# A change to a kernel

A Trainium2 kernel in Tile for eight cores. Each change is traced through the code before it is run; then its result is given, and at the end why.

## The inputs

From the reference program:

~~~python
D_MODEL = 1024
BATCH = 1
SEQ = 2048
DEPTH = 1
HEAD_DIM = 64
RET_WIDTH = D_MODEL // 4
RET_HEADS = RET_WIDTH // HEAD_DIM
RET_CHUNK = 128
CONV_WIDTH = D_MODEL // 4
CONV_K = 3
NSA_WIDTH = D_MODEL // 2
NSA_HEADS = NSA_WIDTH // HEAD_DIM
NSA_KV_GROUPS = 2
NSA_HPG = NSA_HEADS // NSA_KV_GROUPS
NSA_KV_WIDTH = NSA_KV_GROUPS * HEAD_DIM
CMP_LEN = 32
CMP_STRIDE = 16
SLC_LEN = 64
SLC_TOPK = 8
SLC_QBLOCK = 32
WIN_LEN = 256
WIN_QBLOCK = 128
MIX_WIDTH = RET_WIDTH + CONV_WIDTH + NSA_WIDTH
D_FF = 4 * D_MODEL
XPOS_BASE = 10000.0
EPS = 1e-6
NEG_INF = -1e30
FORCE_BONUS = 1e4
IN_WIDTHS = (RET_WIDTH,) * 4 + (CONV_WIDTH,) * 3 + (NSA_WIDTH,) + (NSA_KV_WIDTH,) * 6 + (3 * NSA_HEADS,)
IN_WIDTH = sum(IN_WIDTHS)
kernel_name = 'hybrid_retnet_shortconv_nsa_block'
_drawn_inputs = setup_float32
def setup_float32(seed: int = 0) -> dict:
    key = jax.random.key(0)
    ks = jax.random.split(key, 18)
    f32 = jnp.float32
    def nrm(k, shape, scale):
        return jax.random.normal(k, shape, f32) * scale
    return {
        'x': nrm(ks[0], (BATCH, SEQ, D_MODEL), 1.0),
        'norm_mix': 1.0 + nrm(ks[1], (DEPTH, D_MODEL), 0.05),
        'w_in': nrm(ks[2], (DEPTH, D_MODEL, IN_WIDTH), D_MODEL ** -0.5),
        'conv_w': nrm(ks[3], (DEPTH, CONV_K, CONV_WIDTH), CONV_K ** -0.5),
        'nsa_q_norm': 1.0 + nrm(ks[4], (DEPTH, HEAD_DIM), 0.05),
        'nsa_k_norm': 1.0 + nrm(ks[5], (DEPTH, HEAD_DIM), 0.05),
        'cmp_pe_k': nrm(ks[6], (DEPTH, CMP_LEN, HEAD_DIM), 0.1),
        'cmp_w1_k': nrm(ks[7], (DEPTH, CMP_LEN * HEAD_DIM, HEAD_DIM), (CMP_LEN * HEAD_DIM) ** -0.5),
        'cmp_w2_k': nrm(ks[8], (DEPTH, HEAD_DIM, HEAD_DIM), HEAD_DIM ** -0.5),
        'cmp_pe_v': nrm(ks[9], (DEPTH, CMP_LEN, HEAD_DIM), 0.1),
        'cmp_w1_v': nrm(ks[10], (DEPTH, CMP_LEN * HEAD_DIM, HEAD_DIM), (CMP_LEN * HEAD_DIM) ** -0.5),
        'cmp_w2_v': nrm(ks[11], (DEPTH, HEAD_DIM, HEAD_DIM), HEAD_DIM ** -0.5),
        'w_out': nrm(ks[12], (DEPTH, MIX_WIDTH, D_MODEL), MIX_WIDTH ** -0.5),
        'norm_mlp': 1.0 + nrm(ks[13], (DEPTH, D_MODEL), 0.05),
        'w_up': nrm(ks[14], (DEPTH, D_MODEL, D_FF), D_MODEL ** -0.5),
        'w_down': nrm(ks[15], (DEPTH, D_FF, D_MODEL), D_FF ** -0.5),
    }
def setup_float32(seed=0):
    import zlib
    import numpy as np
    out = dict(_drawn_inputs(seed))
    spreads = {}
    factors = {'nsa_q_norm': 8.0, 'nsa_k_norm': 8.0, 'cmp_pe_k': 8.0, 'cmp_pe_v': 3.375}
    for name, (base, spread) in spreads.items():
        noise = np.random.default_rng([zlib.crc32(name.encode()), seed]).standard_normal(out[name].shape)
        drawn = base * np.exp(spread * noise) if base else spread * noise
        out[name] = jnp.asarray(drawn.astype(out[name].dtype))
    for name, factor in factors.items():
        out[name] = (out[name] * factor).astype(out[name].dtype)
    return out
def setup_inputs():
    return {k: jnp.asarray(v).astype(jnp.bfloat16) for k, v in setup_float32(0).items()}
~~~

## The kernel

This version passes the check below. Parts that the changes do not touch are left out, as marked.

~~~python
import numpy as np
import ml_dtypes
import concourse.bass as bass
import concourse.tile as tile
from concourse import mybir
F32 = mybir.dt.float32
BF = mybir.dt.bfloat16
FH = mybir.dt.float16
ALU = mybir.AluOpType
AF = mybir.ActivationFunctionType
AX = mybir.AxisListType
P = 128
EPS = 1e-6
NEG = -60000.0
GROUPS = [list(range(8))]
# ... lines 16 to 88 left out
def kernel(tc, ins, outs):
    nc = tc.nc
    V, S, G, T, SY = nc.vector, nc.scalar, nc.gpsimd, nc.tensor, nc.sync
    pid = nc.partition_id()
# ... lines 93 to 97 left out
    def rs_a(pool, ss, n, shape, newton=True):
        ln = pool.tile(list(shape), F32, name="rs_ln", tag="rs_ln%d" % shape[1])
        ms = pool.tile(list(shape), F32, name="rs_ms", tag="rs_ms%d" % shape[1])
        V.tensor_scalar(out=ms[:], in0=ss, scalar1=1.0 / n, scalar2=EPS, op0=ALU.mult, op1=ALU.add)
        S.activation(out=ln[:], in_=ms[:], func=AF.Ln)
        S.activation(out=ln[:], in_=ln[:], func=AF.Exp, scale=-0.5)
# ... lines 104 to 107 left out
        V.tensor_tensor(out=y2[:], in0=y[:], in1=y[:], op=ALU.mult)
        V.tensor_tensor(out=y2[:], in0=y2[:], in1=ms[:], op=ALU.mult)
        V.tensor_scalar(out=y2[:], in0=y2[:], scalar1=-0.5, scalar2=1.5, op0=ALU.mult, op1=ALU.add)
        V.tensor_tensor(out=out, in0=y[:], in1=y2[:], op=ALU.mult)
    with tc.sbuf_pool(name="cst", bufs=1) as cst, \
# ... lines 113 to 120 left out
        attp = att.__enter__()
        win = tc.sbuf_pool(name="win", bufs=1, side="right")
# ... lines 123 to 133 left out
        S.dma_start(out=idb[:], in_=tab["idb"][:, :])
        S.dma_start(out=gT[:], in_=ins["norm_mix"][0].rearrange("(k p) -> p k", p=P))
        SY.dma_start(out=xb[:, 0, :], in_=xd[bass.ds(offs[0], 128), :])
        SY.dma_start(out=xb[:, 1, :], in_=xd[bass.ds(offs[1], 128), :])
        SY.dma_start(out=wA[:], in_=wv[:, :, 2304:2560])
        S.dma_start(out=id32[:], in_=tab["id32"][:, :])
        SY.dma_start(out=xh[0:2, :], in_=xd[bass.ds(1918 - pid * 128, 2), :])
        SY.dma_start(out=xh[2:4, :], in_=xd[bass.ds((pid * 128 + 2046) % 2048, 2), :])
        SY.dma_start(out=wQ[:], in_=wv[:, :, 1792:2304])
        w1all = winp.tile([P, 2, 32, P], BF, name="w1all", tag="w1wc")
        pe_n = winp.tile([32, 2, 128], BF, name="pe_n")
        for i, nm in enumerate(("k", "v")):
            SY.dma_start(out=w1all[0:64, i, :, 0:64], in_=ins["cmp_w1_" + nm][0].rearrange("(p d) e -> d p e", d=64))
            for c in range(2):
                SY.dma_start(out=pe_n[:, i, c * 64:c * 64 + 64], in_=ins["cmp_pe_" + nm][0])
            G.memset(w1all[0:64, i, :, 64:128], 0.0)
            G.memset(w1all[64:128, i, :, 0:64], 0.0)
        w2b = attp.tile([P, 2, P], BF, name="w2b")
        w2f = attp.tile([P, 2, P], F32, name="w2f")
        V.memset(w2b[:], 0.0)
        hmask = winp.tile([P, 1], F32, name="hmask")
        SY.dma_start(out=wB[:], in_=wv[:, :, 2560:3096])
        id16 = cst.tile([P, P], FH, name="id16")
        SY.dma_start(out=id16[:], in_=tab["id16"][:, :])
        gq = attp.tile([64, 2], BF, name="gq")
        SY.dma_start(out=gq[:, 0:1], in_=ins["nsa_q_norm"].rearrange("a d -> d a"))
        SY.dma_start(out=gq[:, 1:2], in_=ins["nsa_k_norm"].rearrange("a d -> d a"))
        SY.dma_start(out=hmask[:], in_=tab["hmask"][bass.ds(pid * 128, 128), :])
        SY.dma_start(out=wR[:, :, 0:512], in_=wv[:, :, 256:768])
        xpos = winp.tile([P, 2, 2, 8, 32], F32, name="xpos")
        selt = attp.tile([P, 2, 64], F32, name="selt")
        cmpm = attp.tile([P, 2, 128], FH, name="cmpm")
        for s in range(2):
            SY.dma_start(out=xpos[:, s].rearrange("p a h d -> p (a h d)"), in_=tab["xpos"][bass.ds(offs[s], 128), :])
        SY.dma_start(out=wR[:, :, 512:768], in_=wv[:, :, 0:256])
        SY.dma_start(out=wR[:, :, 768:1024], in_=wv[:, :, 768:1024])
        for i, nm in enumerate(("k", "v")):
            for c in range(2):
                SY.dma_start(out=w2b[c * 64:c * 64 + 64, i, c * 64:c * 64 + 64], in_=ins["cmp_w2_" + nm][0])
        for s in range(2):
            SY.dma_start(out=cmpm[:, s, :], in_=tab["cmpm"][bass.ds(offs[s], 128), :])
        KSR = attp.tile([97, 16, 2, 128], FH, name="KSR")
        KSO = attp.tile([97, 2, 2, 128], FH, name="KSO")
        KWR = attp.tile([64, 12, 512], FH, name="KWR", tag="kwr")
        KWO = attp.tile([97, 2, 2, 128], FH, name="KWO")
        KWG = attp.tile([97, 2, 2, 2, 128], FH, name="KWG")
        VSO = attp.tile([P, 2, 2, 65], BF, name="VSO")
        VWO = attp.tile([P, 2, 2, 65], BF, name="VWO")
        VSR = attp.tile([P, 16, 2, 65], BF, name="VSR")
        VWR = attp.tile([P, 12, 260], BF, name="VWR", tag="vwr")
        VWG = attp.tile([P, 2, 2, 130], BF, name="VWG")
        STO = attp.tile([P, 256], BF, name="STO")
        STR = attp.tile([P, 8, 256], BF, name="STR")
        ABO = attp.tile([P, 64], F32, name="ABO")
# ... lines 188 to 194 stand in the diff
        SY.dma_start(out=KWGf[64:97, :], in_=tab["pen"][bass.ds(pid * 33, 33), :])
        SY.dma_start(out=QWf[64:96], in_=tab["qaug"][:, :])
        wmask = cst.tile([P, 384], FH, name="wmask")
        SY.dma_start(out=wmask[:], in_=tab["wmask"][:, :])
        m01 = cst.tile([P, P], F32, name="m01")
        SY.dma_start(out=m01[:], in_=tab["m01"][:, :])
        gdec = attp.tile([P, 2], F32, name="gdec")
        SY.dma_start(out=gdec[:], in_=tab["gdec"][:, :])
        cw = attp.tile([P, 2, 3], F32, name="cw")
        cwb = attp.tile([P, 2, 3], BF, name="cwb")
        for i in range(2):
            SY.dma_start(out=cwb[:, i, :], in_=ins["conv_w"][0][:, i * 128:(i + 1) * 128].rearrange("k c -> c k"))
        SY.dma_start(out=KSO[64:97].rearrange("p a b c -> p (a b c)"), in_=tab["kaug"][:, :])
        SY.dma_start(out=KSR[64:97].rearrange("p r g c -> p (r g c)"), in_=tab["eind"][:, :])
        for s in range(2):
            SY.dma_start(out=selt[:, s, :], in_=tab["sel"][bass.ds(offs[s], 128), :])
        mxb = attp.tile([P, 2, 11], F32, name="mxb")
        SY.dma_start(out=mxb[:].rearrange("p a b -> p (a b)"), in_=tab["mxb"][bass.ds(pid * 128, 128), :])
        vmask = attp.tile([P, 7, 2], F32, name="vmask")
        SY.dma_start(out=vmask[:].rearrange("p a b -> p (a b)"), in_=tab["vmask"][bass.ds(pid * 128, 128), :])
        gmT = cst.tile([P, 8], BF, name="gmT")
        SY.dma_start(out=gmT[:], in_=ins["norm_mlp"][0].rearrange("(k p) -> p k", p=P))
        mixT = cst.tile([P, 8, 256], BF, name="mixT")
        G.memset(KWR[:, 0:2, :], 0.0)
        G.memset(VWR[:, 0:2, :], 0.0)
        G.memset(VSO[:, :, :, 64:65], 1.0)
        G.memset(VWO[:, :, :, 64:65], 1.0)
        cctx = tc.collective(replica_groups=GROUPS, sems=6,
                             shared_outs=[ABR[:], KSR[0:64], VSR[:], KWR[:, 2:10, :], VWR[:, 2:10, :], STR[:]])
        cc = cctx.__enter__()
        sAB, sKS, sVS, sKW, sVW, sST = cc.sems
        def send(out, in_, sem, pat="R p f -> S p R f"):
            return cc.remote_dma_broadcast_einops(out, in_, remote_sem=sem, repeat=pat)
        def recv(sem, inc, out):
            cc.wait_inc(sem, inc, acquire=[out])
        ET = mybir.EngineType
        man = tc.manual_schedule(engines={ET.PE, ET.Pool, ET.DVE, ET.Activation})
        man.__enter__()
        ones = winp.tile([P, P], F32, name="ones")
        hTh = winp.tile([P, 8, 260], FH, name="hTh")
        hTl = winp.tile([P, 8, 256], FH, name="hTl")
# ... lines 236 to 243 left out
        for s in range(2):
            for hf in range(2):
                pt = PM(BF)
# ... lines 247 to 257 left out
        S.activation(out=sqj[0:4], in_=xh[:], func=AF.Square, accum_out=ss3[0:4, 2:3])
# ... lines 259 to 265 left out
        V.tensor_scalar(out=dg[0:4, 256:260], in0=id32[0:4, 0:4], scalar1=rs3[0:4, 2:3], scalar2=None, op0=ALU.mult)
# ... lines 267 to 273 left out
        prs = PM()
# ... lines 275 to 277 left out
        S.copy(out=rsb[:], in_=prs[:, 0:260])
        def proj(pp, w, c0, n, s, part=0, of=1):
# ... lines 280 to 285 left out
        V.tensor_tensor(out=kc32[:], in0=pk[:, 0:256], in1=rsb[:, 0:256], op=ALU.mult)
        S.copy(out=kcE[:, 0, 0:256], in_=kc32[:])
        V.tensor_tensor(out=vcE[:, 0:256], in0=pk[:, 512:768], in1=rsb[:, 0:256], op=ALU.mult)
        V.tensor_tensor(out=kcE[:, 1, 0:256], in0=kc32[:], in1=kcE[:, 0, 0:256], op=ALU.subtract)
# ... lines 290 to 295 left out
        S.copy(out=kcE[:, 0, 256:288], in_=ppe[:, 0:32])
        S.copy(out=vcE[:, 256:288], in_=ppe[:, 32:64])
# ... lines 298 to 314 left out
        V.tensor_copy(out=abl[:], in_=pv4[:, :, 1, :])
        V.tensor_tensor(out=abs_[:, 0:2, :], in0=pv4[:, :, 0, :], in1=abl[:], op=ALU.add)
        V.tensor_copy(out=abs_[:, 2:4, :], in_=pab[:, 72:108].rearrange("c (b h) -> c b h", b=2))
        V.tensor_copy(out=ABO[:].rearrange("p (a h) -> p a h", a=4), in_=abs_[:, :, 0:16])
        incAB = send(ABR[:], ABO[:], sAB)
        recv(sAB, incAB, ABR[:])
        wk = tc.sbuf_pool(name="wk", bufs=1)
# ... lines 322 to 331 left out
        V.tensor_tensor(out=hTh[:, :, 256:260], in0=pth[:, 0:32].rearrange("p (k t) -> p k t", k=8),
                        in1=gT[:].unsqueeze(2).broadcast_to([P, 8, 4]), op=ALU.mult)
# ... lines 334 to 344 left out
        gcol = attp.tile([64, 1], F32, name="gcol")
        V.tensor_scalar(out=gcol[:], in0=gq[:, 0:1], scalar1=0.125, scalar2=None, op0=ALU.mult)
        V.tensor_tensor(out=gcol[:], in0=gcol[:], in1=gq[:, 1:2], op=ALU.mult)
        rs2b = winp.tile([P, 260], F32, name="rs2b", tag="dg")
        V.tensor_tensor(out=rs2b[:], in0=rsb[:], in1=rsb[:], op=ALU.mult)
        V.tensor_scalar(out=rs2b[:, 258:260], in0=rs2b[:, 258:260], scalar1=hmask[:], scalar2=None, op0=ALU.mult)
# ... lines 351 to 358 left out
        V.tensor_scalar(out=ce[:], in0=cT[:], scalar1=-80.0, scalar2=None, op0=ALU.max)
        def sigm(t):
            S.activation(out=t, in_=t, func=AF.Exp, scale=-1.0)
            S.activation(out=t, in_=t, func=AF.Ln, bias=ones[:, 0:1])
            S.activation(out=t, in_=t, func=AF.Exp, scale=-1.0)
        sigm(ce[:])
        V.tensor_copy(out=w2f[:], in_=w2b[:])
        rq = winp.tile([P, 16], F32, name="rq")
        rs_b(winp, rq[:], stq)
        V.tensor_tensor(out=cT[:], in0=cT[:], in1=ce[:], op=ALU.mult)
        V.tensor_tensor(out=zq[:].rearrange("p s h d -> p (s h) d"), in0=zq[:].rearrange("p s h d -> p (s h) d"),
                        in1=rq[:].unsqueeze(2).broadcast_to([P, 16, 64]), op=ALU.mult)
        kn = winp.tile([P, 2, 4, 64], FH, name="kn", tag="kn")
# ... lines 372 to 374 left out
        def b_ev(s, pp):
            pv = pp.rearrange("p (a b c) -> p a b c", a=2, b=2)
            rs = rs3[:, s:s + 1]
            S.activation(out=sqk[:, s].rearrange("p (a g) d -> p a (g d)", a=2), in_=pv[:, :, 0, :], func=AF.Square, scale=rs)
            S.activation(out=zk[:, s].rearrange("p (a g) d -> p a (g d)", a=2), in_=pv[:, :, 0, :], func=AF.Copy, scale=rs)
            for a, vo in enumerate((VSO, VWO)):
                S.activation(out=vo[:, s, :, 0:64], in_=pv[:, a, 1, :].rearrange("p (g d) -> p g d", g=2), func=AF.Copy, scale=rs)
            V.reduce_sum(out=ssk[:, s * 4:s * 4 + 4], in_=sqk[:, s], axis=AX.X)
# ... lines 383 to 386 left out
        gts = attp.tile([P, 2, 24], F32, name="gts")
# ... lines 388 to 391 left out
        def k_out(s):
            pt = PM(FH)
            for i in range(4):
                T.transpose(pt[0:64, i * 128:(i + 1) * 128], kn[:, s, i, :], id16[:])
            S.copy(out=KWO[0:64, s].rearrange("p g k -> p (g k)"), in_=pt[0:64, 256:512])
            V.tensor_copy(out=KSO[0:64, s].rearrange("p g k -> p (g k)"), in_=pt[0:64, 0:256])
        def q_out(s):
            for g in range(2):
# ... lines 400 to 407 stand in the diff
        sg = attp.tile([P, 2, 256], F32, name="sg")
        def ret_mm(s, pr_, hf):
            proj(pr_[:, hf * 512:hf * 512 + 512], wR, hf * 512, 512, s)
        zzs, zgs = {}, {}
        def ret_e1(s, pr_):
            rs = rs3[:, s:s + 1]
            zz = winp.tile([P, 8, 64], F32, name="zz", bufs=4, tag="z2k")
            zzs[s] = zz
            S.activation(out=zz[:, 4:8, :].rearrange("p h d -> p (h d)"), in_=pr_[:, 0:256], func=AF.Copy, scale=rs)
            S.activation(out=zv[:, s, :], in_=pr_[:, 256:512], func=AF.Copy, scale=rs)
            S.activation(out=zz[:, 0:4, :].rearrange("p h d -> p (h d)"), in_=pr_[:, 512:768], func=AF.Copy, scale=rs)
            S.activation(out=sg[:, s, :], in_=pr_[:, 768:1024], func=AF.Copy, scale=rs)
        def ret_e2(s):
            zr = zzs[s][:].rearrange("p h (d two) -> p h d two", two=2)
            ko = kq[:, s].rearrange("p h (d two) -> p h d two", two=2)
            ca, sa = xpos[:, s, 0], xpos[:, s, 1]
            tt = winp.tile([P, 4, 8, 32], F32, name="tt", tag="wA")
            t1, t2, t3, t4 = (tt[:, i] for i in range(4))
            zgs[s] = winp.tile([P, 256], F32, name="zg", tag="kc32")
            G.tensor_scalar(out=zgs[s][:], in0=sg[:, s, :], scalar1=-80.0, scalar2=None, op0=ALU.max)
            G.tensor_tensor(out=t3, in0=zr[:, :, :, 1], in1=ca, op=ALU.mult)
            G.tensor_tensor(out=t4, in0=zr[:, :, :, 0], in1=sa, op=ALU.mult)
            G.tensor_tensor(out=ko[:, :, :, 1], in0=t3, in1=t4, op=ALU.add)
            V.tensor_tensor(out=t1, in0=zr[:, :, :, 0], in1=ca, op=ALU.mult)
            V.tensor_tensor(out=t2, in0=zr[:, :, :, 1], in1=sa, op=ALU.mult)
            V.tensor_tensor(out=ko[:, :, :, 0], in0=t1, in1=t2, op=ALU.subtract)
        def ret_e3(s):
            sigm(zgs[s][:])
            G.tensor_tensor(out=sg[:, s, :], in0=sg[:, s, :], in1=zgs[s][:], op=ALU.mult)
        qkT = attp.tile([P, 2, 4, 128], BF, name="qkT")
        scT = attp.tile([P, 2, 4, 128], BF, name="scT")
        def ret_state(s):
            pst = PM()
            for hp in range(2):
                T.matmul(pst[:, hp * 128:(hp + 1) * 128], lhsT=kq[:, s, 4 + hp * 2:6 + hp * 2, :].rearrange("p h d -> p (h d)"),
                         rhs=zv[:, s, hp * 128:(hp + 1) * 128], start=True, stop=True)
            for hp in range(2):
                for o in range(2):
                    ro = slice(o * 64, o * 64 + 64)
                    c0 = s * 128 + hp * 64
                    S.activation(out=STO[ro, c0:c0 + 64], in_=pst[ro, hp * 128 + o * 64:hp * 128 + o * 64 + 64],
                                 func=AF.Copy, scale=gdec[ro, hp:hp + 1])
        def ret_T(s):
            pt = PM(BF)
            for i in range(4):
                T.transpose(pt[:, i * 128:(i + 1) * 128], kq[:, s, 2 * i:2 * i + 2, :].rearrange("p h d -> p (h d)"), idb[:])
            S.copy(out=qkT[:, s].rearrange("p h q -> p (h q)"), in_=pt[:])
        def ret_scores(s):
            psc = PB()
            for h in range(4):
                ro = slice((h % 2) * 64, (h % 2) * 64 + 64)
                c0 = (h % 2) * 512 + (h // 2) * 128
                T.matmul(psc[:, c0:c0 + 128], lhsT=qkT[ro, s, 2 + h // 2, :], rhs=qkT[ro, s, h // 2, :],
                         start=True, stop=True)
            for o in range(2):
                V.tensor_tensor(out=scT[:, s].rearrange("p (a o) q -> p o a q", o=2)[:, o],
                                in0=psc[:, o * 512:o * 512 + 256].rearrange("p (h q) -> p h q", h=2),
                                in1=m01[:].unsqueeze(1).broadcast_to([P, 2, 128]), op=ALU.mult)
# ... lines 466 to 476 left out
        S.activation(out=sqc[:].rearrange("p g d -> p (g d)"), in_=pkc[:, 0:128], func=AF.Square)
        S.copy(out=kc[:].rearrange("p g d -> p (g d)"), in_=pkc[:, 0:128])
        V.reduce_sum(out=ssc[:], in_=sqc[:], axis=AX.X)
# ... lines 480 to 484 left out
        V.tensor_tensor(out=kc[:], in0=kc[:], in1=rcc[:].unsqueeze(2).broadcast_to([P, 2, 64]), op=ALU.mult)
        S.copy(out=vc[:].rearrange("p g d -> p (g d)"), in_=pkc[:, 128:256])
# ... lines 487 to 490 left out
        kcT = wkp.tile([64, 2, 128], F32, name="kcT")
        S.copy(out=kcT[:].rearrange("p g n -> p (g n)"), in_=ptc[0:64, 0:256])
        q_out(0)
        stk = rs_a(winp, ssk[:], 64.0, (P, 8))
        V.tensor_tensor(out=kn[:].rearrange("p s k d -> p (s k) d"), in0=zk[:].rearrange("p s k d -> p (s k) d"),
                        in1=stk[0][:].unsqueeze(2).broadcast_to([P, 8, 64]), op=ALU.mult)
# ... lines 497 to 503 left out
        cst_ = {}
        def cmp_a(c):
            s, g = units[c]
            pt = PM()
# ... lines 508 to 514 stand in the diff
            V.tensor_scalar(out=mx[:], in0=mx[:], scalar1=-0.5 * NEG, scalar2=None, op0=ALU.min)
            cst_[c] = (pt, mx)
        def cmp_b(c):
            s, g = units[c]
            pt, mx = cst_[c]
            sm = wkp.tile([P, 4], F32, name="smc", bufs=2)
            sc = wkp.tile([P, 4, 128], F32, name="sc", bufs=2)
            for h in range(4):
                S.activation(out=sc[:, h, :], in_=pt[:, h * 128:(h + 1) * 128], func=AF.Exp, bias=mx[:, h:h + 1],
                             accum_out=sm[:, h:h + 1])
# ... lines 525 to 532 left out
        def cmp_b2(c):
            pcb = wkp.tile([P, 4, 128], BF, name="pcb", bufs=2)
            S.copy(out=pcb[:], in_=cst_[c][:])
            cst_[c] = pcb
        def cmp_c(c):
# ... lines 538 to 540 left out
            pcT = wkp.tile([P, 4, 128], BF, name="pcT", tag="prw", bufs=6)
            S.copy(out=pcT[:].rearrange("p h q -> p (h q)"), in_=ptp[:])
            cst_[c] = pcT
        def cmp_d(c0):
            acc = PM()
            for c in (c0, c0 + 1):
                for h in range(4):
                    o = (c - c0) * 256 + h * 64
                    T.matmul(acc[:, o:o + 64], lhsT=cst_[c][:, h, :], rhs=vc[:, units[c][1], :], start=True, stop=True)
            s = units[c0][0]
            gv = gts[:, s, :].rearrange("p (h b) -> p h b", b=3)[:, :, 0]
            V.tensor_tensor(out=onsa[:, s], in0=acc[:].rearrange("p (h d) -> p h d", h=8),
                            in1=gv.unsqueeze(2).broadcast_to([P, 8, 64]), op=ALU.mult)
# ... lines 554 to 570 left out
        def conv_u(i):
# ... lines 572 to 591 left out
        def win_s(u):
            s, g = units[u]
            mx = wkp.tile([P, 4], FH, name="mxw", bufs=2)
            for hp in range(2):
# ... lines 596 to 606 left out
                V.tensor_reduce(out=mx[:, hp * 2:hp * 2 + 2],
                                in_=pb[:].rearrange("p (h c) -> p h c", h=2)[:, :, 0:384],
                                axis=AX.X, op=ALU.max, negate=True)
            wst[u] = mx
        def win_row(u):
            s, g = units[u]
            pr = PM()
            for h in range(4):
                T.matmul(pr[96:97, h * 128:(h + 1) * 128], lhsT=wst[u][:, h:h + 1], rhs=id16[:], start=True, stop=True,
                         tile_position=(0, 96))
            S.copy(out=QW[96:97, s, g].rearrange("p h q -> p (h q)"), in_=pr[96:97, :])
        def win_t(u):
            s, g = units[u]
            out = []
            qr = QW[0:97, s, g].rearrange("p h q -> p (h q)")
            for kt in range(3):
                lh = KWG[0:97, s, kt, g, :] if kt < 2 else KWO[0:97, s, g, :]
                pt = PM()
                if kt != 1:
                    T.matmul(pt[:].rearrange("p (h q) -> p h q", h=4), lhsT=wmask[:, kt * 128:(kt + 1) * 128],
                             rhs=id16[:].unsqueeze(1).broadcast_to([P, 4, 128]), start=True, stop=False)
                T.matmul(pt[:], lhsT=lh, rhs=qr, start=(kt == 1), stop=True)
                pr = wkp.tile([P, 4, 128], FH, name="prw", tag="prw", bufs=6)
                S.activation(out=pr[:].rearrange("p h q -> p (h q)"), in_=pt[:], func=AF.Exp)
                out.append(pr)
            wst[u] = out
# ... lines 633 to 640 left out
        def win_v(u):
            s, g = units[u]
            acc = PM()
            av = acc[:, 0:260].rearrange("p (h c) -> p h c", h=4)
            for kt in range(3):
                vv = VWG[:, s, kt, g * 65:(g + 1) * 65] if kt < 2 else VWO[:, s, g, :]
                for h in range(4):
                    T.matmul(av[:, h, :], lhsT=wst[u][kt][:, h, :], rhs=vv, start=(kt == 0 and h == 0),
                             stop=(kt == 2), skip_group_check=True)
            gv = gts[:, s, :].rearrange("p (h b) -> p h b", b=3)[:, g * 4:g * 4 + 4, 2]
            finish(av, gv, onsa[:, s, g * 4:g * 4 + 4, :], [P, 4], "fw")
        def choose():
# ... lines 653 to 659 left out
            msk = wkp.tile([P, 4, 32], FH, name="msk")
# ... lines 661 to 664 left out
            for c in range(4):
                m8 = wkp.tile([P, 8], F32, name="m8", bufs=4)
# ... lines 667 to 673 left out
                                in1=selt[:, s, 32:64].unsqueeze(1).broadcast_to([P, 2, 32]), op=ALU.mult)
            V.tensor_scalar(out=msk[:], in0=im2[:], scalar1=1.0, scalar2=-NEG, op0=ALU.subtract, op1=ALU.mult)
            return msk
        def mask_T(msk):
            pm = PM(FH)
# ... lines 679 to 697 stand in the diff
                G.tensor_tensor(out=TS[:, c + 1], in0=TS[:, c], in1=gdec[:].unsqueeze(2).broadcast_to([P, 2, 64]), op=ALU.mult)
                G.tensor_tensor(out=TS[:, c + 1], in0=TS[:, c + 1],
                                in1=STR[:, rk_, sl * 128:(sl + 1) * 128].rearrange("p (a e) -> p a e", a=2), op=ALU.add)
            return TS
        def ret_pick(TS):
            V.tensor_copy(out=SBo[:, 0], in_=TS[:, bass.ds(15 - pid, 1)].rearrange("p o a e -> p (o a) e"))
            V.tensor_copy(out=SBo[:, 1], in_=TS[:, bass.ds(pid, 1)].rearrange("p o a e -> p (o a) e"))
        def ret_out(s):
            zo = wkp.tile([P, 4, 64], F32, name="zo", bufs=1, tag="z1a")
            sq = wkp.tile([P, 4, 64], F32, name="sqo", bufs=1, tag="z1b")
            for o in range(2):
                po = PM()
                ro = slice(o * 64, o * 64 + 64)
                for a in range(2):
                    h = 2 * a + o
                    T.matmul(po[:, a * 64:a * 64 + 64], lhsT=scT[:, s, h, :], rhs=zv[:, s, h * 64:(h + 1) * 64], start=True, stop=False)
                    T.matmul(po[:, a * 64:a * 64 + 64], lhsT=qkT[ro, s, a, :], rhs=SBo[ro, s, a, :], start=False, stop=True)
                pov = po[:, 0:128].rearrange("p (a d) -> p a d", d=64)
                V.tensor_copy(out=zo[:].rearrange("p (a o) d -> p o a d", o=2)[:, o], in_=pov)
            V.tensor_tensor(out=sq[:], in0=zo[:], in1=zo[:], op=ALU.mult)
            sso = wkp.tile([P, 4], F32, name="sso", bufs=2)
            V.reduce_sum(out=sso[:], in_=sq[:], axis=AX.X)
            return zo, sq, sso
        def ret_fin(s, st):
            zo, sq, sso = st
            ro = rs_a(wkp, sso[:], 64.0, (P, 4))[0]
            G.tensor_tensor(out=sq[:], in0=zo[:], in1=ro[:].unsqueeze(2).broadcast_to([P, 4, 64]), op=ALU.mult)
            G.tensor_tensor(out=ynat[:, s, 0:256], in0=sq[:].rearrange("p h d -> p (h d)"), in1=sg[:, s, :], op=ALU.mult)
        sst_ = {}
        sunits = [(0, 0), (0, 1), (1, 0), (1, 1)]
        dsl = [bass.ds(((pid + (j + 1)) >> 3).with_bounds(min_val=0, max_val=1), 1) for j in range(7)]
        def gather_q(p0, p1):
            for j in range(7):
                SY.dma_start(out=QD[p0:p1, j].rearrange("p g h q -> p (g h q)"),
                             in_=QS[p0:p1, dsl[j]].rearrange("p o g h q -> p (o g h q)"))
        def gather_k():
            V.tensor_copy(out=KSD.rearrange("p j g k -> p j (g k)"),
                          in_=KSR[:, bass.ds(pid + 1, 7)].rearrange("p j g k -> p j (g k)"))
        def gather_v():
            for g in range(2):
                G.tensor_tensor(out=V01[:, :, g], in0=VSR[:, bass.ds(pid + 1, 7), g, :].unsqueeze(2).broadcast_to([P, 7, 2, 65]),
                                in1=vmask[:].unsqueeze(3).broadcast_to([P, 7, 2, 65]), op=ALU.mult)
        def sel_s(u):
# ... lines 741 to 755 left out
            for hh in range(2):
                h = hp * 2 + hh
                for i in range(2):
# ... lines 759 to 765 left out
                    V.tensor_reduce(out=mxp[:, hh, 2 + 4 * i:6 + 4 * i], in_=pb[:].rearrange("p (j k) -> p j k", j=4),
                                    axis=AX.X, op=ALU.max, negate=True)
# ... lines 768 to 776 left out
        def sel_row(u):
            g, hp = sunits[u]
            hs = slice(hp * 2, hp * 2 + 2)
            pr = PM()
            for s in range(2):
                for hh in range(2):
                    c0 = (s * 2 + hh) * 128
                    T.matmul(pr[96:97, c0:c0 + 128], lhsT=sst_[u][:, s, hh:hh + 1], rhs=id16[:], start=True, stop=True,
                             tile_position=(0, 96))
            rowv = pr[96:97, :].rearrange("p (s h q) -> p s h q", s=2, h=2)
            if u < 2:
                S.copy(out=QS[96:97, :, g, hs, :], in_=rowv)
            else:
                V.tensor_copy(out=QS[96:97, :, g, hs, :], in_=rowv)
            for j in range(7):
                SY.dma_start(out=QD[96:97, j, g, hs, :].rearrange("p h q -> p (h q)"),
                             in_=QS[96:97, dsl[j], g, hs, :].rearrange("p o h q -> p (o h q)"))
        SIZES = (4, 4, 3, 3, 3)
        def sel_fin(u, av):
# ... lines 796 to 798 left out
            rc = wkp.tile([P, 2, 2], F32, name="rc", tag="fsr", bufs=2)
# ... lines 800 to 802 left out
            tmp = wkp.tile([P, 2, 2, 64], F32, name="ftmp", tag="fwt", bufs=2)
            V.tensor_tensor(out=tmp[:], in0=av[..., 0:64], in1=rc[:].unsqueeze(3).broadcast_to([P, 2, 2, 64]), op=ALU.mult)
            (V if u == 3 else G).tensor_tensor(
                out=ynat[:, :, 256 + h0 * 64:384 + h0 * 64].rearrange("p s (h d) -> p s h d", h=2),
                in0=onsa[:, :, h0:h0 + 2, :], in1=tmp[:], op=ALU.add)
        def sel_t(u, gi):
            g, hp = sunits[u]
            hs = slice(hp * 2, hp * 2 + 2)
            n, i0 = SIZES[gi], sum(SIZES[:gi])
            pb = PB()
            for i in range(n):
                t_ = i0 + i
                o = pb[:, i * 256:(i + 1) * 256]
                if t_ < 2:
                    T.matmul(o.rearrange("p (h q) -> p h q", h=2), lhsT=wmask[:, 256:384],
                             rhs=id16[:].unsqueeze(1).broadcast_to([P, 2, 128]), start=True, stop=False)
                    kk, qq = KSO[0:97, t_, g, :], QS[0:97, t_, g, hs, :]
# ... lines 820 to 828 stand in the diff
                    sst_["acc"] = ACC()
                acc = sst_["acc"][:, 0:260].rearrange("p (h c) -> p h c", h=2)
                for i in range(n):
                    t_ = i0 + i
                    for hh in range(2):
                        if t_ < 10:
                            sl = t_ if t_ < 2 else 0
                            vv = VSO[:, t_, g, :] if t_ < 2 else VSR[:, 6 + t_, g, :]
                            o = acc[:, hh, sl * 65:(sl + 1) * 65]
                        else:
                            vv, o = V01[:, t_ - 10, g].rearrange("p s d -> p (s d)"), acc[:, hh, :]
                        T.matmul(o, lhsT=pr[:, i, hh, :], rhs=vv, start=(t_ == 0 and hh == 0), stop=True, skip_group_check=True)
                if gi == len(SIZES) - 1:
                    sel_fin(u, sst_["acc"][:, 0:260].rearrange("p (h s c) -> p s h c", h=2, s=2))
            return pv
        ss = [sel_s(u) for u in range(4)]
        def steps(u, n):
            for _ in range(n):
                next(ss[u], None)
# ... lines 848 to 855 left out
        incKW = send(KWR[:, 2:10, :], KWO[0:64].rearrange("p s g k -> p (s g k)"), sKW)
        incVW = send(VWR[:, 2:10, :], VWO[:].rearrange("p s g d -> p (s g d)"), sVW)
        incKS = incVS = 0
        for s in range(2):
            incKS += send(KSR[0:64, s * 8:(s + 1) * 8].rearrange("p r g k -> p r (g k)"),
                          KSO[0:64, s].rearrange("p g k -> p (g k)"), sKS)
            incVS += send(VSR[:, s * 8:(s + 1) * 8].rearrange("p r g d -> p r (g d)"),
# ... lines 863 to 869 left out
        V.tensor_copy(out=cw[:], in_=cwb[:])
# ... lines 871 to 888 left out
        recv(sKW, incKW, KWR[:, 2:10, :])
        recv(sVW, incVW, VWR[:, 2:10, :])
        for i in range(2):
            G.tensor_copy(out=KWR[:, 10 + i, 0:256], in_=KWR[:, 9 - i, 256:512])
            G.tensor_copy(out=VWR[:, 10 + i, 0:130], in_=VWR[:, 9 - i, 130:260])
        win_slices()
# ... lines 895 to 958 stand in the diff
                T.transpose(pt[:, i * 128:(i + 1) * 128], ynat[:, s, t_ * 128:(t_ + 1) * 128], idb[:])
            m = tl[0] if tl[0] < 2 else tl[0] + 2
# ... lines 961 to 967 stand in the diff
                T.matmul(pso[s][c], lhsT=mixT[:, kt, s * 128:(s + 1) * 128], rhs=wo[:, kt, c * 512:(c + 1) * 512],
                         start=False, stop=(last and i == len(kts) - 1))
        def out_0(s, c, kts):
            if pso[s][c] is None:
                pso[s][c] = (PM if s == 0 else PB)()[:, 0:512]
                T.matmul(pso[s][c], lhsT=idb[:], rhs=xb[:, s, c * 512:(c + 1) * 512], start=True, stop=False)
            out_mm(s, c, kts, False)
        def out_1(s, c):
            cs = slice(c * 512, (c + 1) * 512)
# ... lines 977 to 993 stand in the diff
                for _ in range(2):
                    if queue:
                        steps(queue.pop(0), 1)
# ... lines 997 to 1018 stand in the diff
        out_0(1, 0, (0, 1, 2, 3, 4, 5, 6))
        mix_T(0, (5,))
        mix_T(1, (5,))
        out_1(0, 0)
        out_1(0, 1)
        out_0(1, 1, (0, 1, 2, 3, 4, 5, 6))
        wm2p.__exit__(None, None, None)
        wk.__exit__(None, None, None)
        att.__exit__(None, None, None)
        with tc.sbuf_pool(name="mlp", bufs=1) as mp:
            wdn = mp.tile([P, 32, 1024], BF, name="wdn")
            wdv = ins["w_down"][0].rearrange("(f p) c -> p f c", p=P)
            for i in range(8):
                SY.dma_start(out=wdn[:, i * 4:i * 4 + 4, :], in_=wdv[:, i * 4:i * 4 + 4, :])
            h2T = mp.tile([P, 8, 256], FH, name="h2T")
            def h2_T(s):
                for hf in range(2):
                    pt = PM(FH)
                    for k in range(4):
                        kt = hf * 4 + k
                        T.transpose(pt[:, k * 128:(k + 1) * 128], x1h[:, s, kt * 128:(kt + 1) * 128], id16[:])
                    V.tensor_tensor(out=h2T[:, hf * 4:hf * 4 + 4, s * 128:(s + 1) * 128],
                                    in0=pt[:].rearrange("p (k t) -> p k t", k=4),
                                    in1=gmT[:, hf * 4:hf * 4 + 4].unsqueeze(2).broadcast_to([P, 4, 128]), op=ALU.mult)
            uT = mp.tile([P, 32, 256], BF, name="uT")
            def up(pu, f, s0, n):
                for kt in range(8):
                    T.matmul(pu, lhsT=wu[:, kt, f * 128:(f + 1) * 128], rhs=h2T[:, kt, s0:s0 + n], start=(kt == 0), stop=(kt == 7))
            def up_out(pu, dst, k):
                ur = mp.tile([P, 512], BF, name="ur", bufs=3)
                urv = ur[:].rearrange("p (f t) -> p f t", f=k)
                S.activation(out=ur[:], in_=pu, func=AF.Relu)
                V.tensor_tensor(out=dst, in0=urv, in1=urv, op=ALU.mult)
# ... lines 1052 to 1060 stand in the diff
                    up(pu[:, i * 128:(i + 1) * 128], f4 * 4 + i, 0, 128)
                if f4 == 0:
                    h2_T(1)
                up_out(pu[:], uT[:, f4 * 4:f4 * 4 + 4, 0:128], 4)
            for f4 in range(2):
# ... lines 1066 to 1071 left out
                for i in range(2):
                    up(pu[:, i * 256:(i + 1) * 256], f2 * 2 + i, 0, 256)
                up_out(pu[:], uT[:, f2 * 2:f2 * 2 + 2, :], 2)
            ev = [wm.tile([P, 8, 1024], BF, name="ev0", tag="wo"), wm.tile([P, 8, 1024], BF, name="ev1", tag="wu")]
            pieces = ((0, 0, 512), (0, 512, 512), (1, 0, 256), (1, 256, 256), (1, 512, 256), (1, 768, 128), (1, 896, 128))
# ... lines 1077 to 1086 stand in the diff
            def arrive(k):
                s, c0, n = pieces[k]
                every = ev[s][:, :, c0:c0 + n]
                oc.wait_inc(oc.sems[k], incs[k], acquire=[every])
                if s == 1:
                    SY.dma_start(out=od[0:1024, c0:c0 + n].rearrange("(r p) c -> p r c", p=P), in_=every)
                else:
                    for r in range(8):
                        blk = 15 - r
                        SY.dma_start(out=od[blk * 128:(blk + 1) * 128, c0:c0 + n], in_=every[:, r, :])
            incs = []
            for k, (s, c0, n) in enumerate(pieces):
                po = PM()
                for f in range(32):
# ... lines 1101 to 1107 stand in the diff
                if k < 5:
                    arrive(k)
                elif k == 6:
                    arrive(5)
                    arrive(6)
            octx.__exit__(None, None, None)
        wmp.__exit__(None, None, None)
        man.__exit__(None, None, None)
~~~

## The check

Each version is built for the chip and then run in the instruction-level simulator with its race detector on. The run must end, and the outputs must be finite and agree with the reference within bounds. A version can fail by a data race, a semaphore race, a deadlock, NaN or inf, wrong values, a read of memory that it has not written, or a refusal by the build. The simulator fills memory that was never written with NaN and refuses most reads of bytes that still belong to an earlier tile. Tile gives a tile its slot at its first write; tiles of one tag take their slots in the order in which the code first writes them, while other ready work may be reordered; a deadlock over slots is found when the kernel is built.

## Change 1, to the kernel above

~~~diff
--- before.py
+++ after.py
@@ -188,7 +188,7 @@
         ABR = attp.tile([P, 8, 64], F32, name="ABR")
         QS = attp.tile([97, 2, 2, 4, 128], FH, name="QS")
         QW = attp.tile([97, 2, 2, 4, 128], FH, name="QW")
-        Q32 = cst.tile([64, 2, 2, 4, 128], F32, name="Q32", tag="x1q")
+        Q32 = [[cst.tile([64, 4, 128], F32, name="Q32", tag="x1q", bufs=4) for _ in range(2)] for _ in range(2)]
         KWGf = KWG[:].rearrange("p a b c d -> p (a b c d)")
         QWf = QW[:].rearrange("p a b c d -> p (a b c d)")
         SY.dma_start(out=KWO[64:97].rearrange("p a b c -> p (a b c)"), in_=tab["kaug"][:, :])
@@ -400,8 +400,8 @@
                 pt = PM()
                 for h in range(4):
                     T.transpose(pt[0:64, h * 128:(h + 1) * 128], zq[:, s, g * 4 + h, :], id32[:])
-                S.activation(out=Q32[:, s, g].rearrange("p h q -> p (h q)"), in_=pt[0:64, :], func=AF.Copy, scale=gcol[:])
-                V.tensor_copy(out=QS[0:64, s, g], in_=Q32[:, s, g])
+                S.activation(out=Q32[s][g][:].rearrange("p h q -> p (h q)"), in_=pt[0:64, :], func=AF.Copy, scale=gcol[:])
+                V.tensor_copy(out=QS[0:64, s, g], in_=Q32[s][g][:])
                 V.tensor_copy(out=QW[0:64, s, g], in_=QS[0:64, s, g])
         zv = attp.tile([P, 2, 256], BF, name="zv")
         kq = winp.tile([P, 2, 8, 64], BF, name="kq")
@@ -508,7 +508,7 @@
             T.matmul(pt[:].rearrange("p (h n) -> p h n", h=4), lhsT=id16[:],
                      rhs=cmpm[:, s, :].unsqueeze(1).broadcast_to([P, 4, 128]), start=True, stop=False, skip_group_check=True)
             for h in range(4):
-                T.matmul(pt[:, h * 128:(h + 1) * 128], lhsT=Q32[:, s, g, h, :], rhs=kcT[:, g, :], start=False, stop=True,
+                T.matmul(pt[:, h * 128:(h + 1) * 128], lhsT=Q32[s][g][:, h, :], rhs=kcT[:, g, :], start=False, stop=True,
                          skip_group_check=True)
             mx = wkp.tile([P, 4], F32, name="mxc", bufs=2)
             V.tensor_reduce(out=mx[:], in_=pt[:].rearrange("p (h n) -> p h n", h=4), axis=AX.X, op=ALU.max, negate=True)
@@ -679,19 +679,19 @@
             for c in range(4):
                 T.transpose(pm[64:96, c * 128:(c + 1) * 128], msk[:, c, :], id16[:])
             for c in range(4):
-                (V.tensor_copy if c % 2 else S.copy)(out=QS[64:96, c // 2, c % 2],
+                V.tensor_copy(out=QS[64:96, c // 2, c % 2],
                               in_=pm[64:96, c * 128:(c + 1) * 128].unsqueeze(1).broadcast_to([32, 4, 128]))
         def win_slices():
             for o in range(2):
-                S.copy(out=KWG[0:64, 0, o].rearrange("p g k -> p (g k)"),
+                V.tensor_copy(out=KWG[0:64, 0, o].rearrange("p g k -> p (g k)"),
                               in_=KWR[:, bass.ds(pid + 4 - o, 1), 0:256].rearrange("p o c -> p (o c)"))
-            S.copy(out=KWG[0:64, 1].rearrange("p o g k -> p o (g k)"), in_=KWR[:, bass.ds(pid, 2), 256:512])
+            V.tensor_copy(out=KWG[0:64, 1].rearrange("p o g k -> p o (g k)"), in_=KWR[:, bass.ds(pid, 2), 256:512])
             for o in range(2):
-                S.copy(out=VWG[:, 0, o], in_=VWR[:, bass.ds(pid + 4 - o, 1), 0:130].rearrange("p o c -> p (o c)"))
-            S.copy(out=VWG[:, 1], in_=VWR[:, bass.ds(pid, 2), 130:260])
+                V.tensor_copy(out=VWG[:, 0, o], in_=VWR[:, bass.ds(pid + 4 - o, 1), 0:130].rearrange("p o c -> p (o c)"))
+            V.tensor_copy(out=VWG[:, 1], in_=VWR[:, bass.ds(pid, 2), 130:260])
         SBo = attp.tile([P, 2, 2, 64], BF, name="SBo")
         def ret_prefix():
-            TS = cst.tile([P, 16, 2, 64], F32, name="TS", tag="x1q")
+            TS = wm2.tile([P, 16, 2, 64], F32, name="TS")
             G.memset(TS[:, 0], 0.0)
             for c in range(15):
                 rk_, sl = (c, 1) if c < 8 else (15 - c, 0)
@@ -820,9 +820,9 @@
                 elif t_ < 10:
                     kk, qq = KSR[0:97, 6 + t_, g, :], QS[0:97, 0, g, hs, :]
                 else:
-                    kk, qq = KSD[0:97, t_ - 10, g, :], QD[0:97, t_ - 10, g, hs, :]
+                    kk, qq = KSD[0:97, t_ - 10, g, :], QS[0:97, dsl[t_ - 10], g, hs, :].rearrange("p o h q -> p (o h) q")
                 T.matmul(o, lhsT=kk, rhs=qq.rearrange("p h q -> p (h q)"), start=(t_ >= 2), stop=True)
-            pr = wm2.tile([P, 4, 2, 128], FH, name="prs", bufs=3)
+            pr = cst.tile([P, 4, 2, 128], FH, name="prs", tag="x1q", bufs=4)
             S.activation(out=pr[:, 0:n].rearrange("p i h q -> p (i h q)"), in_=pb[:, 0:n * 256], func=AF.Exp)
             def pv():
                 if gi == 0:
@@ -895,64 +895,39 @@
         conv_e(1, pcB, None)
         mask_T(msk)
         QD = attp.tile([97, 7, 2, 4, 128], FH, name="QD", tag="kwr")
-        DYN = attp.tile([P, 7, 516], FH, name="DYN", tag="vwr")
-        KSD = DYN[0:97, :, 0:256].rearrange("p j (g k) -> p j g k", g=2)
-        V01 = DYN[:, :, 256:516].rearrange("p j (g s d) -> p j g s d", g=2, s=2)
+        DYN = attp.tile([P, 3612], FH, name="DYN", tag="vwr")
+        KSD = DYN[0:97, 0:1792].rearrange("p (j g k) -> p j g k", j=7, g=2)
+        V01 = DYN[:, 1792:3612].rearrange("p (j g s d) -> p j g s d", j=7, g=2, s=2)
         gather_q(0, 96)
         win_s(0)
         pbB = ACC()
         conv_mm(pbB[:, 0:260], 1, 0)
         conv_e(1, None, pbB)
         sigm(gts[:])
-        win_s(1)
+        win_s(2)
+        win_row(0)
+        cmp_d(0)
+        cmp_d(2)
+        win_t(0)
         ret_e2(0)
-        win_row(0)
-        win_t(0)
         recv(sKS, incKS, KSR[0:64])
         recv(sVS, incVS, VSR[:])
         conv_u(0)
+        gather_v()
+        win_row(2)
         steps(0, 5)
         ret_e3(0)
+        win_t(2)
+        gather_k()
         ret_e2(1)
-        cmp_d(0)
-        cmp_d(2)
-        gather_k()
-        win_row(1)
-        win_t(1)
+        steps(0, 9)
         ret_e3(1)
-        steps(0, 9)
+        sel_row(0)
+        win_v(0)
+        steps(1, 5)
         ret_state(0)
         ret_state(1)
-        sel_row(0)
-        ret_T(0)
-        ret_T(1)
-        conv_u(1)
-        incST = send(STR[:], STO[:], sST)
-        gather_v()
-        win_v(0)
-        steps(1, 5)
-        ret_scores(0)
-        ret_scores(1)
-        win_v(1)
-        win.__exit__(None, None, None)
-        wmp = tc.sbuf_pool(name="wm", bufs=1, side="right")
-        wm = wmp.__enter__()
-        wo = wm.tile([P, 8, 1024], BF, name="wo", tag="wo")
-        wu = wm.tile([P, 8, 4096], BF, name="wu", tag="wu")
-        wuv = ins["w_up"][0].rearrange("(k p) c -> p k c", p=P)
-        wov = ins["w_out"][0].rearrange("(k p) c -> p k c", p=P)
-        def prefetch(i):
-            if i < 2:
-                SY.dma_start(out=wo[:, :, i * 512:(i + 1) * 512], in_=wov[:, :, i * 512:(i + 1) * 512])
-            else:
-                SY.dma_start(out=wu[:, :, (i - 2) * 512:(i - 1) * 512], in_=wuv[:, :, (i - 2) * 512:(i - 1) * 512])
-        wm2p = tc.sbuf_pool(name="wm2", bufs=1, side="right")
-        wm2 = wm2p.__enter__()
-        ynat = wm2.tile([P, 2, 768], BF, name="ynat")
-        prefetch(0)
-        recv(sST, incST, STR[:])
-        cctx.__exit__(None, None, None)
-        TS = ret_prefix()
+        win_v(2)
         def mix_T(s, tl):
             pt = PM(BF)
             for i, t_ in enumerate(tl):
@@ -961,7 +936,6 @@
             V.tensor_copy(out=mixT[:, m:m + len(tl), s * 128:(s + 1) * 128],
                           in_=pt[:, 0:len(tl) * 128].rearrange("p (i t) -> p i t", t=128))
         pso = [[None, None], [None, None]]
-        x1 = cst.tile([P, 2, 1024], F32, name="x1", tag="x1q")
         x1h = cst.tile([P, 2, 1024], FH, name="x1h")
         def out_mm(s, c, kts, last):
             for i, kt in enumerate(kts):
@@ -977,17 +951,15 @@
             out_mm(s, c, (7,), True)
             S.copy(out=x1h[:, s, cs], in_=pso[s][c])
         pend = None
-        npre = 1
+        npre = 0
         queue = [1] * 4 + [2] * 9 + [3] * 9
-        fill = {(0, 0): lambda: win_s(2), (0, 1): lambda: win_row(2), (0, 2): lambda: win_t(2), (0, 3): lambda: win_v(2),
-                (0, 4): lambda: win_s(3), (1, 0): lambda: win_row(3), (1, 1): lambda: win_t(3), (1, 2): lambda: win_v(3),
-                (1, 4): lambda: ret_pick(TS)}
+        fill = {(0, 1): lambda: win_s(1), (0, 4): lambda: win_row(1), (1, 0): lambda: win_t(1), (1, 1): lambda: win_v(1),
+                (1, 2): lambda: win_s(3), (1, 3): lambda: win_row(3), (1, 4): lambda: win_t(3), (2, 0): lambda: win_v(3),
+                (2, 2): lambda: ret_pick(TS)}
         for u in range(4):
             for gi in range(5):
                 pv = sel_t(u, gi)
-                if (gi == 2 and u < 2) or (gi == 1 and u == 2):
-                    sel_row(u + 1)
-                if gi % 2 == 1 or gi == 4:
+                if npre and (gi % 2 == 1 or gi == 4):
                     if npre < 10:
                         prefetch(npre)
                         npre += 1
@@ -997,22 +969,53 @@
                 if pend:
                     pend()
                 pend = pv
+                if (u, gi) in ((0, 1), (1, 1), (2, 0)):
+                    sel_row(u + 1)
                 if (u, gi) in fill:
                     fill[(u, gi)]()
-                if u == 2 and gi in (1, 3):
-                    o_ = ret_out(gi // 2)
-                if u == 2 and gi in (2, 4):
-                    ret_fin(gi // 2 - 1, o_)
-                if u == 2 and gi in (3, 4):
-                    mix_T(gi - 3, (2, 3))
-                if u == 3 and gi < 2:
-                    mix_T(gi, (0, 1))
+                if (u, gi) == (0, 0):
+                    ret_T(0)
+                    ret_T(1)
+                    incST = send(STR[:], STO[:], sST)
+                if (u, gi) == (0, 2):
+                    conv_u(1)
+                    win.__exit__(None, None, None)
+                    wmp = tc.sbuf_pool(name="wm", bufs=1, side="right")
+                    wm = wmp.__enter__()
+                    wo = wm.tile([P, 8, 1024], BF, name="wo", tag="wo")
+                    wu = wm.tile([P, 8, 4096], BF, name="wu", tag="wu")
+                    wuv = ins["w_up"][0].rearrange("(k p) c -> p k c", p=P)
+                    wov = ins["w_out"][0].rearrange("(k p) c -> p k c", p=P)
+                    def prefetch(i):
+                        if i < 2:
+                            SY.dma_start(out=wo[:, :, i * 512:(i + 1) * 512], in_=wov[:, :, i * 512:(i + 1) * 512])
+                        else:
+                            SY.dma_start(out=wu[:, :, (i - 2) * 512:(i - 1) * 512], in_=wuv[:, :, (i - 2) * 512:(i - 1) * 512])
+                    wm2p = tc.sbuf_pool(name="wm2", bufs=1, side="right")
+                    wm2 = wm2p.__enter__()
+                    ynat = wm2.tile([P, 2, 768], BF, name="ynat")
+                    prefetch(0)
+                    npre = 1
+                if (u, gi) == (1, 0):
+                    ret_scores(0)
+                    ret_scores(1)
+                    recv(sST, incST, STR[:])
+                    cctx.__exit__(None, None, None)
+                    TS = ret_prefix()
+                if (u, gi) in ((2, 4), (3, 0)):
+                    ret_fin(u - 2, o_)
+                if (u, gi) in ((2, 3), (2, 4)):
+                    o_ = ret_out(gi - 3)
+                if u == 2 and gi in (1, 2):
+                    mix_T(gi - 1, (2, 3))
+                if u == 3 and gi in (2, 3):
+                    mix_T(gi - 2, (0, 1))
                 if u == 3 and gi in (1, 2):
-                    out_0(0, gi - 1, (2, 3, 4, 5))
+                    mix_T(gi - 1, (4,))
+                if u == 3 and gi in (0, 1):
+                    out_0(0, gi, (2, 3, 4, 5))
                 if u == 3 and gi in (2, 3):
-                    mix_T(gi - 2, (4,))
-                if u == 3 and gi in (3, 4):
-                    out_0(0, gi - 3, (0, 1))
+                    out_0(0, gi - 2, (0, 1))
         out_0(0, 0, (6,))
         pend()
         out_0(0, 1, (6,))
@@ -1052,9 +1055,11 @@
             h2_T(0)
             out_1(1, 0)
             out_1(1, 1)
+            x1 = [[None, None], [None, None]]
             for s in range(2):
                 for c in range(2):
-                    V.tensor_copy(out=x1[:, s, c * 512:(c + 1) * 512], in_=pso[s][c])
+                    x1[s][c] = cst.tile([P, 512], F32, name="x1", tag="x1q", bufs=4)
+                    V.tensor_copy(out=x1[s][c][:], in_=pso[s][c])
             for f4 in range(2):
                 pu = PM()
                 for i in range(4):
@@ -1077,10 +1082,13 @@
             octx = tc.collective(replica_groups=GROUPS, sems=len(pieces), shared_outs=[ev[0][:], ev[1][:]])
             oc = octx.__enter__()
             r2 = mp.tile([P, 2], F32, name="r2")
+            ss2 = mp.tile([P, 2, 2], F32, name="ss2")
             ss = mp.tile([P, 2], F32, name="ss")
-            sj = mp.tile([P, 1024], BF, name="sj")
+            sj = mp.tile([P, 512], BF, name="sj")
             for s in range(2):
-                S.activation(out=sj[:], in_=x1[:, s, :], func=AF.Square, accum_out=ss[:, s:s + 1])
+                for c in range(2):
+                    S.activation(out=sj[:], in_=x1[s][c][:], func=AF.Square, accum_out=ss2[:, s, c:c + 1])
+            V.reduce_sum(out=ss[:], in_=ss2[:], axis=AX.X)
             V.tensor_scalar(out=ss[:], in0=ss[:], scalar1=1.0 / 1024.0, scalar2=EPS, op0=ALU.mult, op1=ALU.add)
             V.reciprocal(out=r2[:], in_=ss[:])
             od = outs[0][0]
@@ -1101,7 +1109,7 @@
                     T.matmul(po[:, 0:n], lhsT=uT[:, f, s * 128:(s + 1) * 128], rhs=wdn[:, f, c0:c0 + n],
                              start=(f == 0), stop=(f == 31))
                 yo = mp.tile([P, 512], BF, name="yo", bufs=2)
-                V.scalar_tensor_tensor(out=yo[:, 0:n], in0=po[:, 0:n], scalar=r2[:, s:s + 1], in1=x1[:, s, c0:c0 + n],
+                V.scalar_tensor_tensor(out=yo[:, 0:n], in0=po[:, 0:n], scalar=r2[:, s:s + 1], in1=x1[s][c0 // 512][:, c0 % 512:c0 % 512 + n],
                                        op0=ALU.mult, op1=ALU.add)
                 incs.append(oc.remote_dma_broadcast_einops(ev[s][:, :, c0:c0 + n], yo[:, 0:n], remote_sem=oc.sems[k],
                                                            repeat="R p f -> S p R f"))
~~~

### Trace

1. The diff, in order.
 - Q32 becomes four [64,4,128] F32 tiles, tag x1q, bufs=4; its writer q_out and its reader cmp_a are re-indexed.
 - mask_T and win_slices move from ACT to DVE.
 - TS moves from cst/x1q to wm2.
 - sel_t reads `QS[0:97, dsl[t_ - 10], g, hs, :]` in place of QD; prs moves from wm2 to cst/x1q.
 - DYN becomes flat [P,3612], with KSD and V01 as two ranges of it.
 - The pre-loop window, retention and gather calls are reordered.
 - ret_T, the STR send, conv_u(1), the win exit, the wm/wm2 opening, ret_scores, recv(sST) and ret_prefix move into the loop.
 - fill, sel_row, ret_out, mix_T and out_0 get new trips.
 - x1 becomes four [P,512] tiles; ss is summed from ss2.

2. Slots of x1q. One Q32 tile is 4*128*4 = 2048 B, prs is 4*2*128*2 = 2048 B, x1 is 512*4 = 2048 B. Four slots make 8192 B, which equals the old Q32 (2*2*4*128*4), so cst does not grow. First writes run Q32 x4, prs x20, x1 x4. Can a prs wait for a Q32 whose reader comes later? The readers are the copy to QS in q_out and the cmp_a matmuls, and cmp_d(2), which closes that chain, precedes the loop. A prs is read by its pv one trip later, so at most two are live. The last one is read by `pend()` after the loop, ahead of the x1 writes. No cycle over slots.

3. Space on the right side. wm2 loses prs (3*2048 = 6144) and gains TS (16*2*64*4 = 8192), so +2048 B beside wo, wu and ynat. win is still closed before wm opens. The absolute total rests on left-out tiles and cannot be formed; the growth is small.

4. DYN. KSD is 7*2*128 = 1792 elements, V01 is 7*2*2*65 = 1820, sum 3612 = 7*516. The ranges are disjoint, and gather_k and gather_v write all that sel_t reads. Both gathers follow recv(sKS) and recv(sVS). gather_k still precedes `steps(0, 9)` and still follows `steps(0, 5)`. VWR's readers in win_slices come earlier in the code, so the vwr slot can pass to DYN.

5. The dynamic QS read. Old data: `QD[p0:p1, j] = QS[p0:p1, dsl[j]]`, with row 96 filled by sel_row. dsl[j] is (pid+j+1)>>3 bounded to 0..1: pid=0 gives 0 for j=0..6; pid=7 gives 1 throughout. Same bytes. The shape is [97,1,2,128] -> [97,2,128] -> [97,256], matching the 256 output columns. Merging a size-1 `o` with `h` already occurs in the sel_row DMA source. Is row 96 written first? sel_row(0) precedes the loop; sel_row(1), (2), (3) come at (0,1), (1,1), (2,0), each before its sel_t. Rows 0..63 come from q_out, 64..95 from mask_T. A runtime offset on a matmul's moving operand is new for PE; partitions still come from dim 0, as the Trainium skill's SBUF page requires, and the offset is an element offset. QD remaining written is harmless.

6. Are the maxima ready for each sel_row? Two steps run per trip, before the new sel_row place. At (0,1): 4 steps, so unit 1 has 5+4 = 9. At (1,1): 14 steps, past 4+9 = 13. At (2,0): 22 = 4+9+9. These are the same counts as the old places, which stood before the next trip's steps.

7. Window tiles. prw has 6 slots shared with four pcT. cmp_d(0) and cmp_d(2) now come before win_t(0), so all pcT have their readers issued. win_t(0) and win_t(2) then hold exactly 6; win_v(0) and win_v(2) release them before win_t(1) at (1,0). mxw has 2: units 0 and 2, each read by its win_row before win_s(1) at (0,1). cmp_d writes onsa before any win_v adds to it, and after sigm(gts).

8. sel_fin reads onsa for both s. `units` is left out, but cmp_d fixes s as shared by c0 and c0+1, so units 0 and 2 are the g=0 pair if g alternates. sel_fin(0) at (1,0) follows win_v(0) and win_v(2); sel_fin(2) at (3,0) follows win_v(1) at (1,1) and win_v(3) at (2,0).

9. Pool lifetimes. Is a winp tile touched after the exit at (0,2)? ret_state (kq) is before the loop, ret_T (kq) at (0,0), conv_u(1) directly before the exit. ret_scores uses qkT and scT, ret_fin uses sg: all attp. ynat is first written by sel_fin(0) at (1,0), after wm2 opens at (0,2); TS at (1,0) likewise. `prefetch` is guarded by `npre`, zero until (0,2). Calls follow at (0,3), (0,4), (1,1), (1,3), (1,4), (2,1), (2,3), (2,4), (3,1): nine, indices 1..9, so wo and all eight wu pieces load.

10. Could conv_u(1) at (0,2) need an ACC bank while sel_t's acc, taken at (0,1), is held? Its body is left out; the printed convolution matmuls go through conv_mm and conv_e. Nothing printed shows such a need.

11. Retention. The send at (0,0) follows ret_state's STO writes; recv(sST) at (1,0) needs this core's send and the peers' sends. ret_prefix at (1,0), ret_pick at (2,2), ret_out(0) at (2,3), ret_fin(0) at (2,4) ahead of ret_out(1), ret_fin(1) at (3,0). The single-buffered z1a and z1b are therefore released in issue order, and o_ is consumed before it is rebound.
 ret_e3(0) still precedes ret_e2(1), so the one zg slot is also in order.

12. Output. mix_T(s,(2,3)) at (2,1), (2,2) follows sel_fin(1) at (2,0), so out_0(0,0,(2,3,4,5)) at (3,0) has kts 4 and 5; 2 and 3 have no printed mix_T writer and would be the convolution's, called earlier. mix_T(0,(4,)) at (3,1) follows sel_fin(2). mix_T(0,(0,1)) at (3,2) precedes out_0(0,0,(0,1)) in that trip; out_0(0,1,(0,1)) is at (3,3). Both pso[0] banks open one trip earlier; each other PM user on the way is evacuated at once.

13. DVE copies: PSUM reads and SBUF register slices with step one are legal there, and Tile waits on their tiles. For x1, c0 = 768 gives c=1, offset 256; c0 = 896 gives 384..512, inside. reduce_sum takes [P,2,2] to [P,2], and both accumulators of each s are written first.

14. Forecast: no failure follows from the printed lines. The riskiest new access is the register-offset QS read on PE, closed by the 0..1 bound in `dsl` and the equality with what gather_q copied. What remains open is the 2 KiB growth and conv_u's unseen body.

Verdict before the run: it passes the check (chance of passing: 82 in 100).

### Result

The version passed the check.

## Why change 1 passed

A near version deadlocked:

~~~text
concourse.bass_interp.DeadlockException: Deadlock detected!
Tile zo_1823 (needed by I-1830, InstTensorCopy from kernel.py::716) is waiting for a slot of tag 'z1a' of pool 'wk' (bufs=1); all of that tag's slots are held by zo_1793.
If the tiles on a line above must be live at the same time, raise bufs= for their tag or give some of them another tag.
Core 0, ins I-1836, InstTensorCopy from kernel.py::716 deadlocked waiting for instruction I-1830, InstTensorCopy from kernel.py::716 to start in instruction I-1836
Core 0, ins I-1837, InstTensorTensor from kernel.py::717 deadlocked waiting for instruction I-1836, InstTensorCopy from kernel.py::716 to complete in instruction I-1837
[cut]
~~~

From that version to this one (the hunks that bear on the fault; 5 others are left out):

~~~diff
--- before.py
+++ after.py
@@ -1003,13 +1003,8 @@
                     cctx.__exit__(None, None, None)
                     TS = ret_prefix()
+                if (u, gi) in ((2, 4), (3, 0)):
+                    ret_fin(u - 2, o_)
                 if (u, gi) in ((2, 3), (2, 4)):
                     o_ = ret_out(gi - 3)
-                if (u, gi) == (2, 3):
-                    o0 = o_
-                if (u, gi) == (2, 4):
-                    o1 = o_
-                    ret_fin(0, o0)
-                if (u, gi) == (3, 0):
-                    ret_fin(1, o1)
                 if u == 2 and gi in (1, 2):
                     mix_T(gi - 1, (2, 3))
~~~

The place most easily broken is the pair of single-slot tiles in `ret_out`: `zo` (tag `z1a`, `bufs=1`) and `sq` (tag `z1b`, `bufs=1`). Both are still used by `ret_fin`: its first multiply reads the one through `in0=zo[:]` and writes the other through `out=sq[:]`, and its second multiply reads `sq`. A second `ret_out` can therefore write `zo` only if the first unit's `ret_fin` has been issued before it.

Here that holds. At trip (2,3) `o_ = ret_out(gi - 3)` gives unit 0. At (2,4) the test `(u, gi) in ((2, 4), (3, 0))` stands above the `ret_out` test, so `ret_fin(0, o_)` comes first and `ret_out(1)` second; at (3,0) `ret_fin(1, o_)` follows.

The near version had `ret_out(1)` first at (2,4), then `o1 = o_` and `ret_fin(0, o0)`. Its message says that `zo_1823` waits for a slot of `z1a`, held by `zo_1793`. `ret_out` is called twice, so the first is unit 1's tile and the second unit 0's. The copy into the new tile waited for a release by `ret_fin(0, o0)`. Its multiply on `G` takes `ro` from `rs_a`, whose `V.tensor_scalar` stands later in the code than that copy on the same engine, DVE, one of the engines given to `manual_schedule`. The rule comes from the message and the code: with `bufs=1`, on an engine given to `manual_schedule`, the last reader and the work it waits for must precede the next tile's first write on that engine.

The trace in hindsight. The forecast was right. Step 11 decided it: "ret_fin(0) at (2,4) ahead of ret_out(1)" and "z1a and z1b are therefore released in issue order" name the slot of the near version's message, `z1a`, and its companion `z1b`.

The recounts agree: four x1q slots of 2048 B make 8192 B; 1792 + 1820 = 3612; the unit steps are 9, 14 against 13, and 22; nine later prefetches follow the first.

Step 8 guessed the order in the unprinted `units`; steps 3 and 10 rested on unprinted tiles and on the body of `conv_u`. The pass settles the 2048 B growth of wm2, the ACC doubt and, for the simulator, the register-offset QS read. None of these was run on a chip.

To carry over. When calls that produce and consume a `bufs=1` tile are rescheduled inside one loop trip under `manual_schedule`, check the textual order of the tests: whatever of the old tile's last reader and the work it waits for runs on the engine of the new tile's first write, one given to `manual_schedule`, must be issued before that write, and holding the old handle under another name does not give the new tile a slot of its own.
